# A change to a kernel

A Trainium2 kernel in raw Bass. Each change is traced through the code before it is run; then its result is given, and at the end why.

## The inputs

From the reference program:

~~~python
D_MODEL = 1024
BATCH = 1
SEQ = 256
DEPTH = 2
CTX_LEN = 256
GRID_W = 64
EPS = 1e-6
N_MOD = 6
HEAD_DIM = 64
ATTN_WIDTH = D_MODEL // 2
N_HEADS = ATTN_WIDTH // HEAD_DIM
N_KV_HEADS = 2
Q_PER_KV = N_HEADS // N_KV_HEADS
ROPE_THETA = 10000.0
ATTN_BLOCK = 128
SSD_WIDTH = D_MODEL - ATTN_WIDTH
SSD_HEAD_DIM = 64
SSD_HEADS = SSD_WIDTH // SSD_HEAD_DIM
SSD_GROUPS = 2
HEADS_PER_GROUP = SSD_HEADS // SSD_GROUPS
D_STATE = 128
CONV_WIDTH = 5
SSD_CHUNK = 128
D_FF = -(-8 * D_MODEL // (3 * 256)) * 256
Q_DIM = N_HEADS * HEAD_DIM
KV_DIM = N_KV_HEADS * HEAD_DIM
BC_DIM = SSD_GROUPS * D_STATE
XBC_DIM = SSD_WIDTH + 2 * BC_DIM
IN_DIM = Q_DIM + 2 * KV_DIM + SSD_WIDTH + XBC_DIM + SSD_HEADS
IN_SPLITS = (Q_DIM, Q_DIM + KV_DIM, Q_DIM + 2 * KV_DIM, Q_DIM + 2 * KV_DIM + SSD_WIDTH,
             Q_DIM + 2 * KV_DIM + SSD_WIDTH + XBC_DIM)
N_HEADS_2 = D_MODEL // HEAD_DIM
N_KV_HEADS_2 = 4
GROUP = N_HEADS_2 // N_KV_HEADS_2
RMS_EPS = 1e-6
NEG_INF = -1e30
def setup_inputs(seed=0):
    out = dict(first_inputs(seed))
    for name, value in second_inputs(seed + 1).items():
        if name != "x":
            out[name + "_2"] = value
    return out
def setup_inputs(seed=0):
    import zlib
    import numpy as np
    out = dict(_drawn_inputs(seed))
    spreads = {}
    factors = {'q_norm': 8.0,
     'k_norm': 8.0,
     'conv_b': 3.399,
     'd_skip': 2.742,
     'attn_gain_2': 3.714,
     'b_ada_2': 3.697,
     'kv_gain_2': 8.0,
     'b_kv_ada_2': 8.0,
     'cmp_pe_k_2': 5.642}
    for name, (base, spread) in spreads.items():
        noise = np.random.default_rng([zlib.crc32(name.encode()), seed]).standard_normal(out[name].shape)
        drawn = base * np.exp(spread * noise) if base else spread * noise
        out[name] = jnp.asarray(drawn.astype(out[name].dtype))
    for name, factor in factors.items():
        out[name] = (out[name] * factor).astype(out[name].dtype)
    return out
~~~

## The kernel

This version passes the check below. Parts that the changes do not touch are left out, as marked.

~~~python
import math
import numpy as np
import concourse.bass as bass
from concourse import mybir
F32 = mybir.dt.float32
I32 = mybir.dt.int32
U32 = mybir.dt.uint32
F32R = mybir.dt.float32r
ALU = mybir.AluOpType
ACT = mybir.ActivationFunctionType
AX = mybir.AxisListType.X
P = 128
# ... lines 13 to 20 left out
LAT, CTX = 0, 1
# ... lines 22 to 35 left out
    def now(self):
        return (self.sem, self.n)
    def wait(self, *marks):
        for sem, value in marks:
            if value > self.met.get(sem.name, 0):
                self.e.wait_ge(sem, value)
                self.met[sem.name] = value
    def op(self, f, *a, after=(), **k):
        self.wait(*after, self.now())
        return self.free(f, *a, **k)
    def put(self, f, *a, after=(), **k):
        self.wait(*after)
        return self.free(f, *a, **k)
    def free(self, f, *a, **k):
        f(*a, **k).then_inc(self.sem, 1)
        self.n += 1
        return self.now()
# ... lines 53 to 55 left out
def bc(ap, axis, n):
    shape = list(ap.shape)
    return ap.unsqueeze(axis).broadcast_to(shape[:axis] + [n] + shape[axis:])
def constants():
    p = np.arange(P)
    tri = (p[:, None] <= p[None, :]).astype(np.float32)
    c = {"ident": np.eye(P, dtype=np.float32), "ones": np.ones((P, P), np.float32)}
    c["tri"] = np.stack([tri, tri.T], 1)
# ... lines 64 to 70 left out
    c["inv"] = np.broadcast_to(inv.astype(np.float32), (P, 32)).copy()
# ... lines 72 to 77 left out
    c["iota"] = np.broadcast_to(np.arange(P, dtype=np.float32), (P, P)).copy()
# ... lines 79 to 81 left out
def build(nc, i, out):
    sp = Engine(nc, nc.sync, "s_sp")
    pe = Engine(nc, nc.tensor, "s_pe")
    ve = Engine(nc, nc.vector, "s_ve")
# ... lines 86 to 91 left out
    def sb_r(name, shape):
        buf = sb(name, shape)
        start = nc.sbuf_base - 4 * int(np.prod(shape[1:]))
        views[buf.name] = nc.alloc_sbuf_tensor_at(name + "_r", shape, F32R, offset=start)
        return buf
    def one_pass(ap):
        return bass.AP(tensor=views[ap.tensor.name], offset=ap.offset, ap=ap.ap)
# ... lines 99 to 103 left out
    arena = sb_r("arena", [P, 11904])
    work = sb_r("work", [P, 3072])
    wide = sb_r("wide", [P, 5216])
# ... lines 107 to 111 left out
    XT = sb_r("XT", [P, KD, T])
    scratch = sb_r("scratch", [P, 2 * D])
    xn, tmp = scratch[:, 0:D], scratch[:, D:2 * D]
    cat = sb_r("cat", [P, NT, D])
    prow = sb("prow", [P, 2, D])
    grow = sb("grow", [P, 2, D])
    w_slots = [Slot(nc, f"s_w{s}", sb_r(f"wslot{s}", [P, 4096])) for s in range(2)]
    d_slots = [Slot(nc, f"s_d{s}", sb_r(f"dslot{s}", [P, 2048])) for s in range(2)]
    ring = {"w": 0, "d": 0}
    psum = nc.alloc_psum_tensor("psum", [P, 8, 512], F32)
    bank_free = [[] for _ in range(8)]
# ... lines 123 to 150 left out
    param(const["ident"][:], nc.inline_tensor(arrays["ident"], name="k_ident").ap())
    ident, ones = const["ident"], const["ones"]
    tri = const["tri"][:].rearrange("p (d i) -> p d i", d=2)
# ... lines 154 to 156 left out
    gcol = sb("gcol", [P, 9, KD])
    gains = [("norm_mix_pre", 0), ("norm_mix_pre", 1), ("norm_ffn_pre", 0), ("norm_ffn_pre", 1),
             ("attn_gain_2", 0), ("attn_gain_2", 1), ("ffn_gain_2", 0), ("ffn_gain_2", 1), ("kv_gain_2", None)]
    for n, (name, l) in enumerate(gains):
        if l is None:
            param(gcol[:, n, :], i[name].rearrange("(p k) -> p k", k=KD))
        elif l == 0:
            param(gcol[:, n:n + 2, :], i[name].rearrange("l (p k) -> p l k", k=KD))
    posi = sb("posi", [P, NT], I32)
    qkn = sb("qkn", [P, 2, 2, HD])
    dtp = sb("dtp", [P, 2, 3, 2, 8])
    ssdn = sb("ssdn", [P, 512])
    wr = sb("wr", [P, KD, NEXP])
    w2 = sb("w2", [P, 2, 2, HD])
# ... lines 171 to 176 stand in the diff
    def ask_late_params():
        for l in range(2):
            late_param(tapsb[0:5, l, :], i["conv_w"][l])
            late_param(tapsb[5:6, l, :], i["conv_b"][l:l + 1])
        for l in range(2):
            late_param(qkn[:, l, 0, :], i["q_norm"][l].partition_broadcast(P))
            late_param(qkn[:, l, 1, :], i["k_norm"][l].partition_broadcast(P))
            for d, way in enumerate(("fwd", "bwd")):
                late_param(dtp[:, l, 0, d, :], i["dt_bias_" + way][l].partition_broadcast(P))
                late_param(dtp[:, l, 1, d, :], i["a_log_" + way][l].partition_broadcast(P))
            late_param(dtp[:, l, 2, 0, :], i["d_skip"][l].partition_broadcast(P))
        for name in arrays:
            if name not in ("sel", "ident"):
                late_param(const[name][:], nc.inline_tensor(arrays[name].reshape(P, -1), name="k_" + name).ap())
# ... lines 191 to 206 left out
    def bank_for_pe(b):
        pe.wait(*bank_free[b])
        return psum[:, b, :]
    def read_by(b, *marks):
        bank_free[b] = list(marks)
    def keep_busy(b, n):
        bk = bank_for_pe(b)
        for _ in range(n):
            t.matmul(bk[:, 0:256], ident[:], bc(ident[:], 1, 2), start=True, stop=True)
# ... lines 216 to 247 left out
    FIRST, MB = 8, 7
# ... lines 249 to 280 left out
    def store_gates(q, summed):
        (name, w, b, nt, first, m, gs), j = mod_tiles[q]
        u = q % 2
        if nt == 3 and j > 0:
            po.wait(summed)
# ... lines 286 to 291 left out
    def modulations():
        load_bias(0)
        fresh = True
        for q, ((name, w, b, nt, first, m, gs), j) in enumerate(mod_tiles):
# ... lines 296 to 298 left out
            for k in range(KD):
# ... lines 300 to 303 left out
                if fresh:
                    pe.wait(*bank_free[MB])
                ends = k == KD - 1 or n == last_half[0]
                for g in range(4):
                    mm = t.matmul(psum[32 * g:32 * g + 32, MB, :], cs[:, k, :], slot.ap[:, g * 512:(g + 1) * 512],
                                  start=fresh, stop=ends, tile_position=(0, 32 * g))
# ... lines 310 to 313 left out
                if ends:
                    summed = ve.op(v.tensor_tensor, stage[:, u], stage[:, u], psum[:, MB, :], ALU.add,
                                   after=[pe.now(), (s_bias[u], bias_n[u])])
                    read_by(MB, summed)
                yield ("half", n)
            store_gates(q, summed)
            if q > 0:
                yield ("sum", q)
            pe.wait(summed, params)
            nw = 4 * m
            for k in range(KD):
                for half in range(2):
                    turned = pe.free(t.matmul, psum[HD * half:HD * half + HD, MB, k * nw:(k + 1) * nw], stage[:, u, k:512:KD],
                                     sel[:, 0:8] if m == 2 else sel[:, 8:12], start=True, stop=True, tile_position=(0, HD * half))
            turned_out[u] = turned
            cols = psum[:, MB, 0:KD * nw].rearrange("p (k g s) -> p g s k", k=KD, g=4)
            for c, pair, which in {0: ((1, 0, 0), (0, 1, 0)), 1: ((1, 1, 1),), 2: ((0, 0, 1),)}[j]:
                for half in range(2):
                    part = slice(HD * half, HD * half + HD)
                    dst, src = col_of[name][part, which, :, c, :], cols[part, 2 * pair + half]
                    if c == 0:
                        ve.put(v.scalar_tensor_tensor, dst, src, 1.0, bc(gcol[part, gs[which], :], 1, m), ALU.add, ALU.mult,
# ... lines 336 to 359 left out
    def prepare(lates):
        for e in (pe, ve, ac, po):
            e.wait(lates)
        for l in range(2):
            bk = bank_for_pe(4 + l)
            for k in range(KD):
                turned = pe.free(t.transpose, bk[:, 6 * k:6 * k + 6], tapsb[0:6, l, k * P:(k + 1) * P], ident[0:6, 0:6])
            ve.put(v.tensor_copy, convp[:, l], bk[:, 0:48].rearrange("p (k j) -> p k j", j=6), after=[turned])
            read_by(4 + l, ve.now())
        bk = bank_for_pe(6)
        for n in range(2):
            turned = pe.free(t.transpose, bk[:, 16 * n:16 * n + 16], pe16[:, n, :], ident[0:16, 0:16])
        ve.put(v.tensor_copy, pe2[:], bk[:, 0:32].rearrange("p (a b) -> p a b", a=2), after=[turned])
        read_by(6, ve.now())
    def rotations():
# ... lines 375 to 384 left out
        ve.op(v.tensor_scalar, kk, kk, magic, None, ALU.subtract)
# ... lines 386 to 434 left out
        ac.op(a.activation, dst, m_, ACT.Sqrt, after=[ve.now()])
        ve.op(v.reciprocal, dst, dst, after=[ac.now()])
# ... lines 437 to 441 left out
    def products3(out_, hi, lo, w_hi, w_lo, start, stop):
        hi, lo, w_hi, w_lo = (one_pass(z) for z in (hi, lo, w_hi, w_lo))
# ... lines 444 to 446 left out
    def high(hi, src):
        return v.tensor_copy(one_pass(hi), src)
    def low(lo, src, hi):
        return v.tensor_tensor(one_pass(lo), src, one_pass(hi), ALU.subtract)
# ... lines 451 to 497 left out
    TB = 4
# ... lines 499 to 514 left out
    dts = at("dts", 29792, 512)[:].rearrange("p (n d t h) -> p n d t h", n=8, d=2, t=TB)
# ... lines 516 to 520 left out
    dec = at("dec", 4096, 2048)[:].rearrange("p (d h q) -> p d h q", d=2, h=8)
# ... lines 522 to 533 left out
        ac.op(a.activation, dst, m_, ACT.Sqrt, after=[ve.now()])
        ve.op(v.reciprocal, dst, dst, after=[ac.now()])
# ... lines 536 to 573 left out
    def dot(limit):
# ... lines 575 to 587 left out
        if k == KD - 1:
            gains_at = {"ada0": (4, 6), "kv": (8,), "ada1": (5, 7)}[name]
            summed = ve.op(v.tensor_tensor, column, column, dot_bias[:, n // KD, :], ALU.add)
            if which is None:
                po.wait(summed)
# ... lines 593 to 606 left out
        ve.op(v.reciprocal, dst, dst, after=[rooted])
# ... lines 608 to 615 left out
    def onward(s, tt, rows_, done, squared, gain, temp, sets, banks, ready, freed=(), t0=0, busy=0):
# ... lines 617 to 651 left out
        def lower(keep):
            while len(late) > keep:
                lo_, hi_, r_, w_, last = late.pop(0)
                mark = ve.put(low, lo_, lo_, hi_, after=[r_])
                if last:
                    ready[w_, t0 + tt] = mark
        for which, hi, lo in sets:
            c_ = cols_for[which]
            lower(0)
            for half in range(2):
                b, engine = banks[half], (ve, ac)[half]
                if which == sets[0][0]:
# ... lines 664 to 667 left out
                    for k in range(4):
                        turned[half] = pe.free(t.transpose, bk[:, k * P:(k + 1) * P], temp[:, 4 * half + k:D:KD], ident[:])
# ... lines 670 to 683 left out
                else:
                    rounded = ac.put(a.activation, one_pass(hi[:, ks]), lo[:, ks], ACT.Copy, after=[engine.now()])
# ... lines 686 to 689 left out
    def modulated(s, tt, temp, normed, which, hi, lo, banks, ready, t0, busy):
        c_, bks, halves, turned = cols_for[which], [], [slice(4 * half, 4 * half + 4) for half in range(2)], {}
        for half, b in enumerate(banks):
# ... lines 693 to 696 left out
            for k in range(4):
                turned[half] = pe.free(t.transpose, bks[half][:, k * P:(k + 1) * P], temp[:, 4 * half + k:D:KD], ident[:])
# ... lines 699 to 702 left out
        second = ac.put(a.activation, one_pass(hi[:, halves[1]]), lo[:, halves[1]], ACT.Copy, after=[of_act])
# ... lines 704 to 708 left out
        first = ac.put(a.activation, one_pass(hi[:, halves[0]]), lo[:, halves[0]], ACT.Copy, after=[of_dve])
        ve.put(low, lo[:, halves[1]], lo[:, halves[1]], hi[:, halves[1]], after=[second])
        yield "late"
        ready[which, t0 + tt] = ve.put(low, lo[:, halves[0]], lo[:, halves[0]], hi[:, halves[0]], after=[first])
# ... lines 713 to 720 left out
    def preload(function):
        loaded[0] += 1
        ac.put(a.activation, tables[:, loaded[0]:loaded[0] + 1], ident[:, 0:1], function)
    class Line:
        def __init__(self, wg, wu, wd, streams, his, slots, dots_, busy=(0, 0)):
# ... lines 726 to 730 left out
            self.w_there, self.d_there, self.w_low, self.d_low, self.high = {}, {}, {}, {}, {}
# ... lines 732 to 760 left out
        def high_w(self, n, half):
            if n < self.n:
                hi, raw = self.part(n, half)
                self.high[n, half] = ac.put(a.activation, one_pass(hi), raw, ACT.Copy,
                                            after=[self.w_there[n][half]] + ([self.hi_free] if self.hi_free else []) +
                                            ([self.up_[n - 2, 1]] if n >= 2 else []))
        def low_w(self, n, half):
            if n < self.n:
                hi, raw = self.part(n, half)
                self.w_low[n, half] = ve.put(low, raw, raw, hi, after=[self.high[n, half]])
        def d_hi(self, n):
            return ld_hi[1 if n == self.n - 1 else 0]
        def high_d(self, n):
            free = [s.reader for s in dot_slots] if n == self.n - 1 else [self.down_[n - 1] if n else self.up_[0, 1]]
            self.high[n] = ac.put(a.activation, one_pass(self.d_hi(n)[:]), d_slots[n % 2].ap[:], ACT.Copy,
                                  after=[self.d_there[n]] + free)
        def low_d(self, n):
            raw = d_slots[n % 2].ap[:]
            self.d_low[n] = ve.put(low, raw, raw, self.d_hi(n)[:], after=[self.high[n]])
# ... lines 780 to 802 left out
        def turn(self, n, tt):
            bk = bank_for_pe(6)
            pe.wait(self.hidden_[n, tt])
            for k in range(2):
                self.turn_[n, tt] = pe.free(t.transpose, bk[:, k * P:(k + 1) * P], lhb[:, tt, k:FCOL:2], ident[:])
        def split_h(self, n, tt):
            src = psum[:, 6, 0:256].rearrange("p (k q) -> p k q", k=2)
            hi, lo = (z[:, n % 2, :, tt * P:(tt + 1) * P] for z in (lhT, lhl))
            rounded = ve.put(high, hi, src, after=[self.turn_[n, tt]] + ([self.down_[n - 2]] if n >= 2 else []))
            self.h_split[n, tt] = ve.put(low, lo, src, hi, after=[rounded])
            read_by(6, self.h_split[n, tt])
        def downs(self, n, tts, groups=range(4)):
            first, last = n % self.per == 0, n % self.per == self.per - 1
            pe.wait(self.d_low[n])
            for tt in tts:
                pe.wait(self.h_split[n, tt])
                q = slice(tt * P, (tt + 1) * P)
                for k, h in [(g // 2, g % 2) for g in groups]:
                    bk = psum[:, 2 * tt + h, :]
                    if first and k == 0:
                        pe.wait(*bank_free[2 * tt + h])
# ... lines 824 to 828 left out
                self.summed[n // self.per, tt] = pe.now()
# ... lines 830 to 832 left out
        def run(self, streams, side, fetch_next, split_next, last_chain, waiting=None, root_first=False):
            self.streams, self.summed = streams, {}
# ... lines 835 to 913 left out
            chains = [last_chain(0, self.summed[p_, 0])]
# ... lines 915 to 931 left out
            return chains[0], last_chain(1, self.summed[p_, 1])
    def norm_ahead(ask):
        ss = st[:, 0:4]
        for t4 in range(TB):
# ... lines 936 to 938 left out
        for t4 in range(TB):
# ... lines 940 to 946 left out
            for half in range(2):
# ... lines 948 to 950 left out
                for k in range(4):
                    turned[t4] = pe.free(t.transpose, bk[:, k * P:(k + 1) * P], xb[:, 4 * half + k:D:KD], ident[:])
                read_by(b, ve.put(v.tensor_copy, xlo[:, 4 * half:4 * half + 4, q], bk.rearrange("p (k q) -> p k q", k=4),
                                  after=[turned[t4]]))
    def modulate_ahead(between_):
# ... lines 956 to 958 left out
        for k in range(KD):
# ... lines 960 to 965 left out
            rounded = ac.op(a.activation, one_pass(xhi[:, k]), xlo[:, k], ACT.Copy, after=[ve.now()])
            if late:
                marks.append(ve.put(low, xlo[:, k - 1], xlo[:, k - 1], xhi[:, k - 1], after=[late]))
# ... lines 969 to 974 left out
        marks.append(ve.put(low, xlo[:, KD - 1], xlo[:, KD - 1], xhi[:, KD - 1], after=[late]))
        return marks
    def joint_in(l):
# ... lines 978 to 1003 left out
        def split_tile(j):
            split_of[j] = []
            hi, tile = hi_of_tile(j), tile_of[j]
            for half in range(2):
                ks = slice(4 * half, 4 * half + 4)
                rounded = ac.put(a.activation, one_pass(hi[:, ks]), tile[:, ks], ACT.Copy, after=[landed[j][half]])
                split_of[j].append(ve.put(low, tile[:, ks], tile[:, ks], hi[:, ks], after=[rounded]))
        def split_first(half):
            hi, tile, ks = hi_of_tile(0), tile_of[0], slice(4 * half, 4 * half + 4)
            rounded = ac.put(a.activation, one_pass(hi[:, ks]), tile[:, ks], ACT.Copy, after=[landed[0][half]])
            yield
            split_of.setdefault(0, []).append(ve.put(low, tile[:, ks], tile[:, ks], hi[:, ks], after=[rounded]))
# ... lines 1016 to 1026 left out
        def turn_x(t4):
# ... lines 1028 to 1030 left out
            for b in range(4):
                turned = pe.free(t.transpose, bk[:, b * P:(b + 1) * P], xbcT[:, b, s, c0:c0 + P], ident[:])
            read_by(b_, ac.put(a.activation, xtok[:, t4, :], bk, ACT.Copy, after=[turned]))
        def turn_b(s):
# ... lines 1035 to 1037 left out
            for n in range(4):
                c0 = 2 + (n // 2) * P
                turned = pe.free(t.transpose, bk[:, n * P:(n + 1) * P], xbcT[:, 4 + n % 2, s, c0:c0 + P], ident[:])
# ... lines 1041 to 1055 left out
        def weigh_q():
            ve.op(v.tensor_tensor, q4, q4, bc(qss.rearrange("p (t h) -> p t h", h=8), 3, HD), ALU.mult)
            ve.op(v.tensor_tensor, q4, q4, bc(bc(qkn[:, l, 0, :], 1, 8), 1, TB - first), ALU.mult)
        def turn_rope(d, o, heads):
            cos, sin = axial[:, :, 0, :], axial[:, :, 1, :]
            ve.op(v.tensor_tensor, o[:, :, :, 0:32], d[:, :, :, 32:64], bc(sin[:, :, 0:32], 2, heads), ALU.mult)
            ve.op(v.tensor_tensor, o[:, :, :, 32:64], d[:, :, :, 0:32], bc(sin[:, :, 32:64], 2, heads), ALU.mult)
            ve.op(v.tensor_tensor, d, d, bc(cos, 2, heads), ALU.mult)
            ve.op(v.tensor_tensor, d, d, o, ALU.add)
        def norm_k():
# ... lines 1066 to 1072 left out
            ve.op(v.tensor_tensor, k4, k4, bc(kss.rearrange("p (t g) -> p t g", g=2), 3, HD), ALU.mult)
            ve.op(v.tensor_tensor, k4, k4, bc(bc(qkn[:, l, 1, :], 1, 2), 1, TB), ALU.mult)
# ... lines 1075 to 1077 left out
        def turn_k():
            for g in range(2):
                bk = bank_for_pe(4 + g)
                pe.wait(ks_["dup"])
                for t4 in range(TB):
                    turned = pe.free(t.transpose, bk[:, t4 * P:(t4 + 1) * P], k_buffers[1][:, t4, g].rearrange("p a f -> p (a f)"),
                                     ident[:])
                read_by(4 + g, ac.put(a.activation, kT[:, g, :], bk, ACT.Copy, after=[turned]))
        def step_sizes():
            xx, e_, u_, ln, m_, dt, dtA, sp_ = (dts[:, n] for n in range(8))
            for d in range(2):
                ve.op(v.tensor_tensor, xx[:, d], kvd[:, :, 256:264], bc(dtp[:, l, 0, d, :], 1, TB), ALU.add,
# ... lines 1090 to 1092 left out
            ac.op(a.activation, e_, e_, ACT.Exp, after=[ve.now()])
            ve.op(v.tensor_scalar, u_, e_, 1.0, None, ALU.add, after=[ac.now()])
            ac.op(a.activation, ln, u_, ACT.Ln, after=[ve.now()])
            ve.op(v.tensor_scalar, u_, u_, 1.0, None, ALU.subtract, after=[ac.now()])
# ... lines 1097 to 1104 left out
            for d in range(2):
                ve.op(v.tensor_tensor, dtA[:, d], dt[:, d], bc(dtp[:, l, 1, d, :], 1, TB), ALU.mult)
# ... lines 1107 to 1127 left out
        def first_layer(j, p_):
# ... lines 1129 to 1150 left out
            elif j == KV:
# ... lines 1152 to 1159 left out
                if p_ == 3:
                    ac.op(a.activation, dtp[:, :, 1], dtp[:, :, 1], ACT.Exp)
# ... lines 1162 to 1263 left out
    def turn_q(first):
        for t4 in range(first, TB):
            b = t4 % 4
            bk = bank_for_pe(b)
            for j in range(4):
                turned = pe.free(t.transpose, bk[:, j * P:(j + 1) * P], qd[:, t4, j * P:(j + 1) * P], ident[:])
# ... lines 1270 to 1274 left out
    def attend(first, cat4, scan_over):
# ... lines 1276 to 1279 left out
        def scores(u):
            t4, h0, nk = units[u]
            nj, g, buf = 512 // nk, h0 // 4, u % 2
            pe.wait(*bank_free[0], *bank_free[1])
# ... lines 1284 to 1292 left out
        def exponents(u):
# ... lines 1294 to 1297 left out
            for m_ in range(2 * nj):
                par_, jj = divmod(m_, nj)
                h = h0 + 2 * jj + par_
                exp_of[u] = ac.put(a.activation, Pj[:, buf, m_ * nk:(m_ + 1) * nk], bk[:, m_, :], ACT.Exp,
# ... lines 1302 to 1304 left out
        def turn(u, half):
# ... lines 1306 to 1309 left out
            for b in range(4):
                c0 = (4 * half + b) * P
                turned[u] = pe.free(t.transpose, bk[:, b * P:(b + 1) * P], Pj[:, buf, c0:c0 + P], ident[:])
# ... lines 1313 to 1318 left out
        def values(u, half):
            t4, h0, nk = units[u]
            nj, g, buf, nb = 512 // nk, h0 // 4, u % 2, nk // P
            if h0 == 0 and half == 0:
                pe.wait(*bank_free[3])
# ... lines 1324 to 1335 left out
            if h0 + 2 * nj == 8:
                inv = smsum[:, t4 % 2]
                ve.put(v.reciprocal, inv, inv, after=[pv_of[u], exp_of[u]])
                outs[t4] = ve.op(v.tensor_tensor, cat4[:, t4, 0:512].rearrange("p (h f) -> p h f", f=HD),
                                 psum[:, 3, :].rearrange("p (h f) -> p h f", f=HD), bc(inv, 2, HD), ALU.mult)
# ... lines 1341 to 1345 left out
            if 1 <= u <= len(units):
                turn(u - 1, 0)
                yield
                turn(u - 1, 1)
            if u < len(units):
                exponents(u)
                yield
            if u >= 2:
                values(u - 2, 0)
                values(u - 2, 1)
                yield
    def scan(l, first, cat4):
        pl = nc.gpsimd
# ... lines 1359 to 1374 stand in the diff
            for m_ in range(4):
                tt, g = m_ // 2, m_ % 2
                c0 = 2 + tt * P
                scored = pe.free(t.matmul, bk[:, m_ * P:(m_ + 1) * P], xbcT[:, 4 + g, n, c0:c0 + P],
                                 xbcT[:, 6 + g, n, c0:c0 + P], start=True, stop=True)
# ... lines 1380 to 1385 stand in the diff
        place = {(1, 0): 0, (0, 1): 1, (2, 0): 2, (3, 1): 3, (3, 0): 4, (2, 1): 5}
        used, state_there = {}, {}
        def heads(ap):
            return ap.rearrange("p (h f) -> p h f", f=HD)
        for n, (d, t4) in enumerate(chain):
            xb = xde[:, n % 2]
            ready = po.put(pl.tensor_tensor, heads(xb), heads(xtok[:, t4]), bc(wde[:, d, t4, :], 2, HD), ALU.mult,
                           after=[weighed] + ([used[n - 2]] if n >= 2 else []))
            b = 4 + n % 3
            bk = bank_for_pe(b)
            pe.wait(ready)
            for g in range(2):
                used[n] = pe.free(t.matmul, bk[:, g * 256:(g + 1) * 256], btok[:, t4, g * P:(g + 1) * P],
                                  xb[:, g * 256:(g + 1) * 256], start=True, stop=True)
            dst = hin[:, place[after_[d, t4], d]]
            if (t4, d) in place:
                ve.put(v.tensor_tensor, heads(dst), heads(hin[:, place[t4, d]]), bc(cd[:, d, t4, :], 2, HD), ALU.mult,
                       after=[grown, ve.now()])
                ve.op(v.tensor_tensor, dst, dst, bk, ALU.add, after=[used[n]])
            else:
                ve.put(v.tensor_copy, dst, bk, after=[used[n]])
            state_there[after_[d, t4], d] = ve.now()
            read_by(b, ve.now())
            yield
        masked, added = None, None
        for t4 in range(first, TB):
            s, c0 = t4 // 2, 2 + (t4 % 2) * P
            y = cat4[:, t4, 512:1024]
            for d in range(2):
                po.put(pl.tensor_tensor, smm[:, d], smat[:, t4], bc(tri[:, d, :], 1, 2), ALU.mult,
                       after=[kept] + ([masked] if masked else []))
            po.wait(*([used["y"]] if "y" in used else []))
            for d in range(2):
                po.put(pl.tensor_tensor, heads(xdt[:, d]), heads(xtok[:, t4]), bc(dt[:, d, t4, :], 2, HD), ALU.mult)
            fed = po.put(pl.tensor_tensor, heads(y), heads(xtok[:, t4]), bc(dtp[:, l, 2, 0, :], 2, HD), ALU.mult)
            decayed, shifted = {}, None
# ... lines 1422 to 1439 stand in the diff
                   dec[:, 0].rearrange("p (g h) q -> p g h q", g=2), bc(smm[:, 0], 2, 4), ALU.mult,
                   after=[decayed[0], fed])
            ways = [d for d in range(2) if (t4, d) in place]
            pe.wait(*bank_free[4], *bank_free[5])
            pe.wait(*(state_there[t4, d] for d in ways))
            for d in ways:
                for g in range(2):
                    carried = pe.free(t.matmul, psum[:, 4 + d, g * 256:(g + 1) * 256], xbcT[:, 6 + g, s, c0:c0 + P],
                                      hin[:, place[t4, d], g * 256:(g + 1) * 256], start=True, stop=True)
            d0, d1 = ways[0], ways[-1] + 1
            ve.put(v.tensor_tensor, th[:, d0:d1].rearrange("p d (h f) -> p d h f", f=HD),
                   psum[:, 4 + d0:4 + d1, :].rearrange("p d (h f) -> p d h f", f=HD), bc(ea[:, d0:d1, t4, :], 3, HD), ALU.mult,
                   after=[carried, grown] + ([added] if added else []))
            for b in (4, 5):
# ... lines 1454 to 1456 left out
            masked = ve.put(v.tensor_tensor, dec[:, 1].rearrange("p (g h) q -> p g h q", g=2),
                            dec[:, 1].rearrange("p (g h) q -> p g h q", g=2), bc(smm[:, 1], 2, 4), ALU.mult, after=[decayed[1]])
# ... lines 1459 to 1461 left out
            for h in range(8):
                for d in range(2):
                    mm = t.matmul(o[:, h * HD:(h + 1) * HD], dec[:, d, h, :], xdt[:, d, h * HD:(h + 1) * HD],
# ... lines 1465 to 1467 left out
            used["y"] = pe.now()
            ve.put(v.tensor_tensor, y, y, o, ALU.add, after=[used["y"], added])
# ... lines 1470 to 1477 left out
        ve.op(v.reciprocal, root, root, after=[rooted])
# ... lines 1479 to 1482 left out
        for t4 in range(first, TB):
# ... lines 1484 to 1522 left out
    def joint_out(l, cat4, keep, fetched, line, ready):
# ... lines 1524 to 1543 left out
        def high_part(j, half):
            ks = slice(4 * half, 4 * half + 4)
            return ac.put(a.activation, one_pass(his[j][:, ks]), parts[j][half], ACT.Copy, after=[landed[j][half]])
        def low_part(j, half, rounded):
            ks = slice(4 * half, 4 * half + 4)
            w_low[j, half] = ve.put(low, parts[j][half], parts[j][half], his[j][:, ks], after=[rounded])
        def split(j, half):
            low_part(j, half, high_part(j, half))
        def turn_cat(t4):
            for half in range(2):
                b = 4 + 2 * (t4 % 2) + half
                bk = bank_for_pe(b)
                for k in range(4):
                    turned = pe.free(t.transpose, bk[:, k * P:(k + 1) * P], cat4[:, t4, 4 * half + k:D:KD], ident[:])
                part = (slice(0, P), slice(4 * half, 4 * half + 4), slice(t4 * P, (t4 + 1) * P))
                src = bk.rearrange("p (k q) -> p k q", k=4)
                rounded = ac.put(a.activation, one_pass(xhi[part]), src, ACT.Copy, after=[turned])
                cat_split[t4] = ve.put(low, xlo[part], src, xhi[part], after=[rounded])
                read_by(b, cat_split[t4])
        def piece(j, t4, between=None):
# ... lines 1564 to 1699 left out
    class Weights:
        def __init__(self, tiles, his, order, now=True, place=None, follows=None):
# ... lines 1702 to 1727 left out
        def split(self, j, free=(), halves=(0, 1)):
# ... lines 1729 to 1738 left out
            for half in halves:
                rounded = ac.put(a.activation, one_pass(hi[half]), parts[half], ACT.Copy, after=[landed[half]] + list(free))
                marks.append(ve.put(low, parts[half], parts[half], hi[half], after=[rounded]))
# ... lines 1742 to 1768 left out
    def rope_both(d, o, heads, after, tiles=slice(0, NT)):
        cos, sin = rope2[:, tiles, 0, :], rope2[:, tiles, 1, :]
        ve.op(v.tensor_tensor, o[:, :, :, 0:32], d[:, :, :, 32:64], bc(sin[:, :, 0:32], 2, heads), ALU.mult, after=after)
        ve.op(v.tensor_tensor, o[:, :, :, 32:64], d[:, :, :, 0:32], bc(sin[:, :, 32:64], 2, heads), ALU.mult)
        ve.op(v.tensor_tensor, d, d, bc(cos, 2, heads), ALU.mult)
        return ve.op(v.tensor_tensor, d, d, o, ALU.add)
    def pairs_T(src, dst, b, n, after):
        bk = bank_for_pe(b)
        pe.wait(after)
        for j in range(n):
            turned = pe.free(t.transpose, bk[:, j * P:(j + 1) * P], src(j), ident[:])
# ... lines 1780 to 1785 left out
    def attend2(units, qTp, kTd, vals, mask, finish, aside, wanted, tail, busy=None):
        exp_of, turned, copied, pv_of, outs, group, ready = {}, {}, {}, {}, {}, {}, {}
        def scores(u):
# ... lines 1789 to 1791 left out
            pe.wait(*bank_free[b0], *bank_free[b0 + 1], *wanted(u))
# ... lines 1793 to 1800 left out
            masked = ve.put(v.tensor_tensor, bk[:, :, k0:nk], bk[:, :, k0:nk], bc(bias[:, k0:nk], 1, m_), ALU.add,
# ... lines 1802 to 1808 left out
        def exponents(u):
# ... lines 1810 to 1812 left out
            sums = sm2[:, group[br, tt, h0 // 8] % 4]
            ac.wait(*ready[u], *([turned[u - 2]] if u >= 2 else []))
            for n in range(2 * nj):
                par_, jj = divmod(n, nj)
                h = h0 + 2 * jj + par_
                exp_of[u] = ac.put(a.activation, Pk[:, buf, n * nk:(n + 1) * nk], bk[:, n, :], ACT.Exp, bias=mx[:, n:n + 1],
                                   scale=0.125, accum_out=sums[:, h % 8:h % 8 + 1])
            for b in (b0, b0 + 1):
                read_by(b, exp_of[u])
        def turn(u, half):
# ... lines 1823 to 1825 left out
            for b in range(4):
                c0 = (4 * half + b) * P
                turned[u] = pe.free(t.transpose, bk[:, b * P:(b + 1) * P], Pk[:, buf, c0:c0 + P], ident[:])
# ... lines 1829 to 1831 left out
        def values(u):
            br, tt, h0, nk = units[u]
            nj, buf, nb = 512 // nk, u % 2, nk // P
            if h0 % 8 == 0:
                pe.wait(*bank_free[6])
# ... lines 1837 to 1872 left out
    class OutProduct:
        def __init__(self, finished):
            self.finished, self.x_split = finished, {}
        def turn_cat(self, tt, banks):
            for half in range(2):
                bk = bank_for_pe(banks[half])
                pe.wait(self.finished[tt])
                for k in range(4):
                    turned = pe.free(t.transpose, bk[:, k * P:(k + 1) * P], cat[:, tt, 4 * half + k:D:KD], ident[:])
                part = (slice(0, P), slice(4 * half, 4 * half + 4), slice(tt * P, (tt + 1) * P))
                src = bk.rearrange("p (k q) -> p k q", k=4)
                rounded = ac.put(a.activation, one_pass(xh_a[part]), src, ACT.Copy, after=[turned])
                self.x_split[tt] = ve.put(low, xl_a[part], src, xh_a[part], after=[rounded])
# ... lines 1886 to 1915 left out
    def sparse_attention(a_in, there, chains, orders, line, ready):
# ... lines 1917 to 1938 left out
        def index_scores(tt):
# ... lines 1940 to 1942 left out
            for r0 in range(0, 8, 2 * nj):
                u = got.setdefault("rounds", 0) % 2
                got["rounds"] += 1
                pe.wait(*bank_free[4], *bank_free[5], got["iq", tt], got["ik", tt])
# ... lines 1947 to 1951 left out
                lifted = ac.put(a.activation, rel[:, u], psum[:, 4:6, :].rearrange("p b n -> p (b n)"), ACT.Relu,
                                after=[qk, got["summed", u]] if ("summed", u) in got else [qk])
# ... lines 1954 to 1963 left out
                got["summed", u] = ve.now()
# ... lines 1965 to 2034 left out
        preload(ACT.Exp)
# ... lines 2036 to 2038 left out
        def finish(br, tt, h0, o, inv):
            finished[tt] = ve.op(v.tensor_tensor, cat[:, tt, h0 * HD:(h0 + 8) * HD].rearrange("p (h f) -> p h f", f=HD), o,
                                 bc(inv, 2, HD), ALU.mult)
# ... lines 2042 to 2098 left out
    def native_attention(b_in, there, chains, orders):
# ... lines 2100 to 2123 left out
        def windows(n):
            for t2 in range(NT):
                bk = bank_for_pe(4 + t2)
                pe.wait(got["dup"])
                for h in range(4):
                    turned = pe.free(t.transpose, bk[:, h * P:(h + 1) * P], kdupb[:, t2, h].rearrange("p a f -> p (a f)"),
                                     ident[:])
# ... lines 2131 to 2159 left out
        def hidden_T():
            bk = bank_for_pe(6)
            pe.wait(got["act"])
            for c in range(2):
                turned = pe.free(t.transpose, bk[:, c * 60:(c + 1) * 60], hid[0:60, c * P:(c + 1) * P], ident[0:60, 0:60])
# ... lines 2165 to 2177 left out
        def compressed_values():
            bk = bank_for_pe(7)
            pe.wait(got["hidT"])
            for q in range(4):
                for g in range(4):
                    for c in range(2):
                        mark = pe.free(t.matmul, bk[32 * q:32 * q + NCMP, g * HD:(g + 1) * HD],
                                       hidT[:, c, g * NCMP:(g + 1) * NCMP], w2[:, 1, c, :], start=(c == 0), stop=(c == 1),
                                       tile_position=(0, 32 * q))
# ... lines 2187 to 2201 left out
        def gates():
            ac.put(a.activation, gcf, projq[:, :, 1024:IN3], ACT.Exp, scale=-1.0, after=[kept[GT, 0], kept[GT, 1]])
# ... lines 2204 to 2207 left out
        def block_scores():
            ve.op(v.memset, pcf, 0.0)
            pe.wait(got["qT", 0], got["qT", 1], got["kc"], *bank_free[4], *bank_free[5])
# ... lines 2211 to 2216 left out
            for b in range(2):
                ve.op(v.tensor_tensor, of_bank[:, b, :, :, 0:NCMP], psum[:, 4 + b, 0:240].rearrange("p (t h n) -> p t h n", t=NT, h=8),
                      bc(cmpmask[:, :, 0, :], 2, 8), ALU.add, after=[scored])
                read_by(4 + b, ve.now())
            ve.op(v.tensor_reduce, cmx[:, 0], rows15, AX, ALU.max)
            ve.op(v.tensor_tensor, rows15, rows15, bc(cmx[:, 0], 2, NCMP), ALU.subtract)
            ac.op(a.activation, rows15, rows15, ACT.Exp, scale=0.125, after=[ve.now()])
            ve.op(v.tensor_reduce, cmx[:, 1], rows15, AX, ALU.add, after=[ac.now()])
            for b in range(2):
                part = of_bank[:, b, :, :, 0:NCMP]
                ve.op(v.tensor_tensor, part, part, bc(cmpmask[:, :, 1, :], 2, 8), ALU.mult)
# ... lines 2228 to 2230 left out
            got["weighed"] = ve.op(v.tensor_tensor, rows15, rows15, bc(cmx[:, 1], 2, NCMP), ALU.mult)
        def block_values():
            for tt in range(NT):
                bk = bank_for_pe(6)
                pe.wait(got["weighed"])
                for g in range(4):
                    c0 = (16 * tt + 4 * g) * 32
                    turned = pe.free(t.transpose, bk[:, g * P:(g + 1) * P], pcf[:, c0:c0 + P], ident[:])
# ... lines 2239 to 2302 left out
        def finish(br, tt, h0, o, inv):
            ve.op(v.tensor_tensor, inv, inv, gcf[:, tt, 3 * h0 + 1 + br:3 * h0 + br + 23:3], ALU.mult)
            ve.op(v.tensor_tensor, bth.rearrange("p (h f) -> p h f", f=HD), o, bc(inv, 2, HD), ALU.mult)
# ... lines 2306 to 2330 left out
    def tail_of(ready, sets, gain, t0=0, rms=True):
        def last_chain(tt, summed):
            rows_ = psum[:, 2 * tt:2 * tt + 2, :].rearrange("p b n -> p (b n)")
            squared = squares(tt, lambda h: psum[:, 2 * tt + h, :], lambda h: ysb[:, tt, h * 512:(h + 1) * 512],
                              (summed, summed)) if rms else None
            return onward(LAT, tt, rows_, (summed, summed), squared, gain(), ysb[:, tt, :], sets(tt), (2 * tt, 2 * tt + 1), ready,
# ... lines 2337 to 2360 left out
    def beside_first():
# ... lines 2362 to 2374 left out
        for tt in range(NT):
            for h in range(2):
                b, summed = 2 * tt + h, line.summed[0, tt]
                ac.put(a.activation, ysb[:, tt, h * 512:(h + 1) * 512], psum[:, b, :], ACT.Copy, after=[summed])
                ctx_squares[tt] = ac.op(a.activation, junk, psum[:, b, :], ACT.Square, accum_out=st[:, 50 + b:51 + b], after=[summed])
# ... lines 2380 to 2417 left out
    orders = [w_slots.index(line.slots[u]) for u in (1, 0)] + [2]
# ... lines 2419 to 2469 left out
    def used(c, g):
# ... lines 2471 to 2510 left out
    onehot2 = sb_r("onehot2", [P, NT, 2, P])
    xf = [(XTe.rearrange("p k q -> p (k q)"), at("xf_lo0", 19072, D)[:]), (at("xf_hi1", 27360, D)[:], at("xf_lo1", 28384, D)[:]),
          (arena[:, 8960:9984], xf_third)]
    xf = [tuple(z.rearrange("p (k q) -> p k q", k=KD) for z in pair) for pair in xf]
# ... lines 2515 to 2517 left out
        bk = bank_for_pe(6 + tt)
# ... lines 2519 to 2558 left out
        bk, bt = bank_for_pe(6), bank_for_pe(7)
# ... lines 2560 to 2584 left out
        ve.put(v.memset, moe_y, 0.0, after=[pe.now()])
# ... lines 2586 to 2624 left out
    def moe_first():
        v_low, v_h, v_tr, v_ev, v_one, v_gated, v_scat, v_sum, v_xl, v_yl = (
            nc.alloc_semaphore("s_qv" + n) for n in ("low", "h", "tr", "ev", "one", "gated", "scat", "sum", "xl", "yl"))
        a_high, a_silu, a_yexp, a_xh = (nc.alloc_semaphore("s_qa" + n) for n in ("high", "silu", "yexp", "xh"))
# ... lines 2629 to 2638 left out
        def high_part(c, g, half):
# ... lines 2640 to 2644 left out
            a.activation(one_pass(hi_of(c, g, half)), raw(c, g, half), ACT.Copy).then_inc(a_high, 1)
        def low_part(c, g, half):
            v.wait_ge(a_high, 2 * place_of[c, g] + half + 1)
            low(raw(c, g, half), raw(c, g, half), hi_of(c, g, half)).then_inc(v_low, 1)
# ... lines 2649 to 2663 left out
        def gate_of(g):
            a.wait_ge(q_use, used(GATE, g))
# ... lines 2666 to 2668 left out
        def hidden(g):
            v.wait_ge(a_silu, g + 1)
            v.wait_ge(q_use, used(UP, g))
# ... lines 2672 to 2681 left out
        def split_h(g):
            v.wait_ge(p_tr, g + 1)
            if g >= 1:
                v.wait_ge(q_use, used(DOWN, g - 1))
            src = psum[:, 4, :].rearrange("p (k q) -> p k q", k=4)
            high(hT4, src).then_inc(v_tr, 1)
            v.wait_ge(v_tr, g + 1)
            low(hl4, src, hT4).then_inc(v_ev, 1)
# ... lines 2690 to 2705 left out
        def pick(p):
# ... lines 2707 to 2715 left out
        def gather_rows(p, r):
# ... lines 2717 to 2720 left out
            else:
                pe.wait(*bank_free[bank])
# ... lines 2723 to 2736 left out
        def split_x_high(p, r):
            a.wait_ge(p_xsum, 4 * p + r + 1)
            if p > 0:
                a.wait_ge(q_use, used(UP, per * (2 * p - 1) - 1))
# ... lines 2741 to 2775 left out
        def rows_out(e):
# ... lines 2777 to 2779 left out
            for h in range(2):
                a.wait_ge(q_use, used(DOWN, per * (e + 1) - 1) - (1 - h if e == NEXP - 1 else 0))
                a.activation(one_pass(yhi[:, h * 512:(h + 1) * 512]), psum[:, h, :], ACT.Copy, scale=gslot).then_inc(a_yexp, 1)
        def rows_low(e):
            if e > 0:
                v.wait_ge(p_back, 4 * e)
            for h in range(2):
                v.wait_ge(a_yexp, 2 * e + h + 1)
                v.scalar_tensor_tensor(one_pass(ylo[h]), psum[:, h, :], gslot, one_pass(yhi[:, h * 512:(h + 1) * 512]), ALU.mult,
                                       ALU.subtract).then_inc(v_yl, 1)
        def back(e, h, tt):
            return 2 + tt if (e, h) == (NEXP - 1, 1) else 6 + tt
        def scatter(e, h):
# ... lines 2793 to 2800 left out
            for tt in range(NT):
                t.matmul(psum[:, back(e, h, tt), :], one_pass(scat[:, tt, :]), one_pass(ylo[h]), start=False, stop=True).then_inc(
# ... lines 2803 to 2891 left out
        def last_rows(h, tt):
# ... lines 2893 to 2896 left out
            summed = ve.op(v.tensor_tensor, x[:, LAT, tt, cols], x[:, LAT, tt, cols], ring4[0][:, part], ALU.add)
# ... lines 2898 to 2945 left out
    def moe(c):
# ... lines 2947 to 2953 left out
        def run(e):
# ... lines 2955 to 2968 left out
            def split_w(i_, u):
# ... lines 2970 to 2972 left out
                high(w_hi[u], lo).then_inc(fs["wh"], 1)
                v.wait_ge(fs["wh"], e * (steps - 1) + i_ + base["wh"])
                low(lo, lo, w_hi[u]).then_inc(fs["wl"], 1)
            def split_d(i_, u):
                v.wait_ge(ds[u].sem, landed(dn_, 16, u, i_))
                v.wait_ge(fs["dn"], at("dn", i_, -1))
                high(d_hi[u], ds[u].ap[:]).then_inc(fs["dh"], 1)
                v.wait_ge(fs["dh"], at("dh", i_, 1))
                low(ds[u].ap[:], ds[u].ap[:], d_hi[u]).then_inc(fs["dl"], 1)
# ... lines 2982 to 3013 left out
            def turn(i_, u):
# ... lines 3015 to 3022 left out
                high(hT1[:, u], src).then_inc(fs["eh"], 1)
                v.wait_ge(fs["eh"], at("eh", i_, 1))
                low(hl1[:, u], src, hT1[:, u]).then_inc(fs["ev"], 1)
# ... lines 3026 to 3036 left out
            def step(i_, u, ahead_=True):
# ... lines 3038 to 3045 left out
                elif isinstance(i_, int):
                    v.wait_ge(fs["xte"], of("xte", 2, 2))
                    high(xe_hi, XTe[:, 4:8]).then_inc(fs["xh"], 1)
                    v.wait_ge(fs["xh"], of("xh", 1, 1))
                    low(xe_lo, XTe[:, 4:8], xe_hi).then_inc(fs["xl"], 1)
# ... lines 3051 to 3188 left out
~~~

## The check

Each version is built for the chip and then run in the instruction-level simulator with its race detector on. The run must end, and the outputs must be finite and agree with the reference within bounds. A version can fail by a data race, a semaphore race, a deadlock, NaN or inf, wrong values, a read of memory that it has not written, or a refusal by the build. The simulator fills memory that was never written with NaN and refuses most reads of bytes that still belong to an earlier tile.

## Change 1, to the kernel above

~~~diff
--- before.py
+++ after.py
@@ -171,6 +171,7 @@
     pe16 = sb("pe16", [16, 2, P])
     convp = sb("convp", [P, 2, KD, 6])
     st = sb("st", [P, 64])
+    pick = sb_r("pick", [P, 128])[:].rearrange("p (s j) -> p s j", s=2)
     rope2 = sb("rope2", [P, NT, 2, HD])
     pe2 = sb("pe2", [P, 2, 16])
     tapsb = prow
@@ -1359,16 +1360,23 @@
         dt, dtA = dts[:, 5], dts[:, 6]
         flat = dts.rearrange("p n d t h -> p n (d t h)")
         acum, tot, ea, cd, dte, wde = (dts[:, n] for n in (0, 1, 2, 3, 4, 7))
+        sums = dts[:, 0:2].rearrange("p n d t h -> p (n d t h)")
+        if l == 0:
+            ve.put(v.tensor_tensor, one_pass(pick[:, 0]), ident[:, 0:64], ident[:, 64:128], ALU.add)
+            ve.put(v.tensor_scalar, one_pass(pick[:, 1]), one_pass(pick[:, 0]), -1.0, None, ALU.mult, after=[ve.now()])
         bk = bank_for_pe(6)
         for d in range(2):
             pe.free(t.matmul, bk[:, 32 * d:32 * d + 32], tri[:, d, :], flat[:, 6, 32 * d:32 * d + 32], start=True, stop=True)
         summed = pe.free(t.matmul, bk[:, 64:128], ones[:], flat[:, 6, :], start=True, stop=True)
-        ve.put(v.tensor_copy, dts[:, 0:2].rearrange("p n d t h -> p (n d t h)"), bk[:, 0:128], after=[summed])
-        read_by(6, ve.now())
+        ve.put(v.tensor_copy, sums, bk[:, 0:128], after=[summed])
+        for g in range(4):
+            d = g % 2
+            across = pe.free(t.matmul, psum[32 * g:32 * g + 32, 6, 128:256], flat[:, 6, 32 * d:32 * d + 32], tri[:, d, :],
+                             start=True, stop=True, tile_position=(0, 32 * g))
         ve.op(v.tensor_tensor, dte, tot, acum, ALU.subtract)
         ac.put(a.activation, dte, dte, ACT.Exp, after=[ve.now()])
         grown = ac.put(a.activation, dts[:, 2:4].rearrange("p n d t h -> p (n d t h)"),
-                       dts[:, 0:2].rearrange("p n d t h -> p (n d t h)"), ACT.Exp)
+                       sums, ACT.Exp)
         weighed = ve.put(v.tensor_tensor, wde, dt, dte, ALU.mult, after=[grown])
         for n in range(first // 2, 2):
             bk = bank_for_pe(4 + n)
@@ -1380,6 +1388,9 @@
             kept = ac.put(a.activation, smat[:, 2 * n:2 * n + 2], bk.rearrange("p (t g q) -> p t g q", t=2, g=2), ACT.Copy,
                           after=[scored])
             read_by(4 + n, kept)
+        ve.put(high, sums, psum[:, 6, 128:256], after=[across, grown])
+        sums_there = ve.op(low, sums[64:128], psum[64:128, 6, 128:256], sums[64:128])
+        read_by(6, sums_there)
         yield
         chain = [(0, 0), (1, 1), (0, 1), (1, 0), (0, 2), (1, 3)]
         after_ = {(0, 0): 1, (0, 1): 2, (0, 2): 3, (1, 1): 0, (1, 0): 3, (1, 3): 2}
@@ -1422,18 +1433,22 @@
             def decay(d):
                 decayed[d] = ac.put(a.activation, dec[:, d], dec[:, d], ACT.Exp, after=[shifted])
             for d in range(2):
-                pe.wait(*bank_free[4], *bank_free[5])
+                pe.wait(*bank_free[4], *bank_free[5], sums_there)
+                row = 32 * d + 8 * t4
+                for b in range(2):
+                    t.matmul(psum[:, 4 + b, :], one_pass(sums), one_pass(bc(pick[:, 1, row + 4 * b:row + 4 * b + 4], 2, P)),
+                             start=True, stop=False)
                 for h in range(8):
                     spread = pe.free(t.matmul, psum[:, 4 + h // 4, (h % 4) * P:(h % 4 + 1) * P],
-                                     dtA[:, d, t4, h:h + 1].broadcast_to([P, P]), tri[:, d, :], start=True, stop=True)
-                pair = psum[:, 4:6, :].rearrange("p b (h q) -> p (b h) q", q=P)
-                ve.put(v.tensor_tensor, dec[:, d], pair, bc(acum[:, d, t4, :], 2, P), ALU.subtract,
-                       after=[spread] + ([used["y"]] if "y" in used else []))
-                for b in (4, 5):
-                    read_by(b, ve.now())
+                                     one_pass(pick[:, 0, row + h:row + h + 1].broadcast_to([P, P])), one_pass(sums),
+                                     start=False, stop=True)
                 if d == 1:
                     decay(0)
-                shifted = ve.op(v.tensor_scalar, dec[:, d], dec[:, d], 0.0, None, ALU.min)
+                pair = psum[:, 4:6, :].rearrange("p b (h q) -> p (b h) q", q=P)
+                shifted = ve.put(v.tensor_scalar, dec[:, d], pair, 0.0, None, ALU.min,
+                                 after=[spread] + ([used["y"]] if "y" in used else []))
+                for b in (4, 5):
+                    read_by(b, shifted)
                 yield
             decay(1)
             ve.put(v.tensor_tensor, dec[:, 0].rearrange("p (g h) q -> p g h q", g=2),
~~~

### Trace

1. Hunks in order.
- Hunk 1: new SBUF buffer `pick`, 128 fp32 per partition (512 bytes), with an F32R view through `sb_r`, seen as `[P, 2, 64]`.
- Hunk 2: `sums` names `dts[:, 0:2]` as 128 columns. For `l == 0` two Vector writes fill `pick`. The copy of bank 6 columns 0:128 stays, but its `read_by(6, ve.now())` goes. Four matmuls `across` write bank 6 columns 128:256, one per quadrant. `grown` only changes its spelling.
- Hunk 3: `high` writes all of `sums` from bank 6 columns 128:256, `low` writes partitions 64:128, and `read_by(6, sums_there)` follows.
- Hunk 4: per `d`, two start matmuls and eight accumulating ones in banks 4 and 5. The subtraction by `acum` goes, and the minimum reads PSUM directly.

2. `pick`, values and names. `pick[p,0,j] = ident[p,j] + ident[p,64+j]`, which is 1 where p mod 64 = j. For j = 0 that is partitions 0 and 64, for j = 63 partitions 63 and 127. `pick[:,1]` is its negative, written after `ve.now()` of the first write. The view is registered by `sb_r`, and the AP keeps its offset and steps. `def pick(p)` in `moe_first` is local to that function. Both halves are written in layer 0 under the F32R view before any PE read, since PE waits `sums_there`, a later count on the same Vector semaphore. This closes.

3. `across`, values. g = 0: stationary `flat[:, 6, 0:32]`, moving `tri[:, 0, :]`, output partitions 0:32. g = 1: columns 32:64, `tri[:, 1, :]`, partitions 32:64. g = 2 repeats g = 0 at 64:96, and g = 3 repeats g = 1 at 96:128. So partition r and partition r + 64 both hold A[r, q], the running sum of column r in the (d, t, h) order. The output starts at partition 32g and the tile position is (0, 32g), which agree. Output is 128 fp32 columns inside one bank.

4. Do the `start=True` flags of `across` harm columns 0:128? The PSUM page of the Trainium skill states that the first matmul of a group clears bits over bank and quadrant and leaves data alone. Nothing accumulates onto columns 0:128 later, so the stored numbers are safe from the flag itself.

5. Order inside bank 6. The PE stream is: two matmuls for columns 0:64, then `summed = pe.free(...)` for 64:128, then the four `across` matmuls by `pe.free`, which holds no wait. The Vector stream has `ve.put(v.tensor_copy, sums, bk[:, 0:128], after=[summed])`. Let PE count be N at `summed`. Vector may start its copy at N, over partitions 0:127 of bank 6. PE at N goes straight to N+1 (quadrant 0), N+2, N+3 and N+4 (quadrant 3), all in bank 6. Is there a wait on PE for the copy? Between `summed` and the loop the printed hunk has only the Vector copy line; no `pe.wait` and no second `bank_for_pe(6)`. The first `bank_for_pe(6)` stood before the copy existed, so it cannot cover it. The old code recorded the copy in `bank_free[6]` and did not write the bank again here; the new code writes it at once.

6. Do disjoint columns (0:128 read, 128:256 written) save it? The same PSUM page states that a TensorE write together with a Vector read in one bank and quadrant is a collision whatever the columns, raised as an error and not arbitrated, with wrong reader data. The copy covers all four quadrants, and each `across` matmul hits one of them. Nothing orders the copy and the matmuls, so they can also meet in time. It happens in both layers. This is a PSUM bank conflict that nothing orders.

7. Overwrite of `sums`. `acum` and `tot` are read by the `dte` subtraction on Vector, then by the Exp `grown` on Scalar. `high` waits `across` and `grown`; `grown` follows the `dte` Exp, whose wait covers the subtraction. `low` goes through `ve.op`, so it waits for `high`. It reads PSUM partitions 64:128 and SBUF partitions 64:128, one PSUM input only. After it partitions 0:64 hold the rounded part and 64:128 the remainder. The printed scan lines no longer read `acum` after this. Whether `at` registers an F32R view for `dts` is in lines left out; other `at` buffers such as `xf_lo0` are evidently split through `one_pass`.

8. Values in banks 4 and 5. For d = 0, t4 = 0: row = 0. b = 0: moving `pick[:,1,0:4]` spread to `[P,4,128]`, 512 columns, gives -A[c, m] at partition m, column (c, q). Then h = 0 adds the picked row of `sums`, A[0, q], on columns 0:128. Result A(q) - A(m), as the removed subtraction gave. Middle trip d = 1, t4 = 1: row 40, h = 5 lands in bank 5 columns 128:256 and picks row 45. Last d = 1, t4 = 3: row 56, h = 7 picks row 63, in range. Each bank is started once across 512 columns before its four additions, and MATMULs complete in program order, so no bit is cleared mid-group.

9. Removed waits. `shifted` keeps `spread` and `used["y"]`, and both banks are marked by `shifted`, so the next `d` waits for the read. `decay(0)` at d = 1 uses `shifted` from d = 0, which wrote `dec[:, 0]`; the Vector write then issued goes to `dec[:, 1]`. `decay(1)` waits the newer mark. `dec[:, 0]` is rewritten next t4 behind `used["y"]`. These close. The growth of 512 bytes cannot be set against a total, because several buffers are in lines left out.

10. Weighing. The arithmetic of the change is sound, and the overwrites of `sums`, `pick` and `dec` are ordered. The unordered pair in bank 6, the Vector copy against the four `across` matmuls, is met on every schedule and in the first scan, before any output exists. The forecast is a race reported on PSUM bank 6; the remaining doubt is whether the check works by bank rather than by byte.

Verdict before the run: it fails with a data race (chance of passing: 22 in 100).

### Result

The version failed with a data race.

~~~text
PsumBankConflict: PSUM bank conflict (core 0): DVE READ(psum) and the earlier PE WRITE(psum) both use PSUM bank 6, partitions 0-31, and nothing orders them: the earlier instruction is PE instruction #717 and engine DVE is only synchronized with PE instructions through #716.
Prior Instruction I-1678 :  PE Matmult out=[dt.float32@psum_set+3200:[[4096, 32], [1, 128]]] in=[dt.float32@c_tri_set:[[256, 128], [1, 128]], dt.float32@dts_135_set+384:[[512, 128], [1, 32]]] start_tensor_calc=True stop_tensor_calc=True tile_size=(128, 32) tile_position=(0, 0)  update:S[s_pe]++1
Current Instruction I-1677 : DVE TensorCopy wait:S[s_pe]>=178 out=[dt.float32@dts_135_set:[[512, 128], [1, 128]]] in=[dt.float32@psum_set+3072:[[4096, 128], [1, 128]]]  update:S[s_ve]++1
~~~

## Trying a fix

Steps 5 and 6 found this fault. PE #717 (offset 3200, `tile_position=(0, 0)`) is the first `across`; the DVE TensorCopy at 3072, with `s_pe` at 178, reads bank 6. A repair must make PE wait for the copy before `across`; no other printed place repeats the slip.

~~~diff
--- before.py
+++ after.py
@@ -1370,4 +1370,5 @@
         summed = pe.free(t.matmul, bk[:, 64:128], ones[:], flat[:, 6, :], start=True, stop=True)
         ve.put(v.tensor_copy, sums, bk[:, 0:128], after=[summed])
+        pe.wait(ve.now())
         for g in range(4):
             d = g % 2
~~~

The wait places all four `across` matmuls after the copy that reads bank 6. The copy waits only for `summed`, issued earlier, so no cycle arises, and no count or buffer changes. The later `high` and `low` reads already follow `across`. The remaining risk is a second fault hidden behind this one, most likely in the split `sums` or the accumulation in banks 4 and 5; the trace found both sound. Chance of passing: 84 in 100.

The patched version stopped with an error in the simulator.

~~~text
RuntimeError: I-1905: start=False matmul into psum outside an open accumulation group in that PSUM bank (none started, already stopped, or the data belongs to another group): missing start=True?
~~~

### A second try, on top of the first

The bank 6 conflict is gone, and a fault it hid shows. The message names only I-1905, a `start=False` matmul with no open group in its bank. In the `d` loop one `start=True, stop=False` matmul opens all 512 columns of bank 4 and one of bank 5. Then h = 0 adds to columns 0:128 of bank 4 with `start=False, stop=True`, which stops that group. The h = 1 matmul, also `start=False`, reaches the same bank after the stop, so I-1905 is likely that one; h = 2 and 3, and 5 to 7 in bank 5, repeat the slip. Step 8 checked cleared bits but not the stops. Each addition needs its own open group. Starting each head on its own 128 columns gives that, and leaves every column closed when Vector reads. A stop on h = 3 and 7 alone would close 512 columns through 128.

~~~diff
--- before.py
+++ after.py
@@ -1437,8 +1437,7 @@
                 pe.wait(*bank_free[4], *bank_free[5], sums_there)
                 row = 32 * d + 8 * t4
-                for b in range(2):
-                    t.matmul(psum[:, 4 + b, :], one_pass(sums), one_pass(bc(pick[:, 1, row + 4 * b:row + 4 * b + 4], 2, P)),
-                             start=True, stop=False)
                 for h in range(8):
+                    t.matmul(psum[:, 4 + h // 4, (h % 4) * P:(h % 4 + 1) * P], one_pass(sums),
+                             one_pass(pick[:, 1, row + h:row + h + 1].broadcast_to([P, P])), start=True, stop=False)
                     spread = pe.free(t.matmul, psum[:, 4 + h // 4, (h % 4) * P:(h % 4 + 1) * P],
                                      one_pass(pick[:, 0, row + h:row + h + 1].broadcast_to([P, P])), one_pass(sums),
~~~

Every addition now follows a start on exactly its own columns, and a later start in the bank clears bits but keeps the finished heads' data, as the eight starts of the old code did. The values stay A(q) - A(m), and `spread` is still the last PE mark. The matmuls rise from ten to sixteen per `d`, with no new waits or space. What remains is a numerical bound or a third hidden fault. Chance of passing: 86 in 100.

The patched version passed the check.

The runs confirm both repairs: the first removed the conflict, the second the group error; nothing ran on a chip. The first is cured; the second try meets a rule of the check alone. "A repair must make PE wait for the copy before `across`" is too strong: the copy could instead have waited for the last `across`. "Each addition needs its own open group" is too strong as well: by the message, a `start=False` matmul needs a group still open in its bank. The patch gives up the overlap of the copy with `across`, and the two 512-column starts per `d`, now eight of 128. That I-1905 is h = 1 stays unconfirmed.

## Why change 1 failed

The deciding rule, from the message and the PSUM page, goes by bank and partitions, not bytes. In the old scan the next printed matmul into bank 6 comes in the `chain` loop, after `bank_for_pe(b)`, and `read_by(6, ve.now())` made that call wait for the copy.

The second fault has its own rule, from the simulator's message: a `start=False` matmul is refused where its bank has no open group, and a `stop=True` closes one. The old code met it because each head had its own `start=True, stop=True` matmul.

A chip would be harmed by the first (not run): the same page measures this overlap as `PSUM_COLLISION`, status 1004, with mostly wrong data for the reader. The page measures no effect of the stop flag, so the second is a rule of the check, and the has_written bits would have let the eight additions accumulate.

The trace in hindsight. The forecast was right. Step 5 decided it by finding no PE wait, and step 6 supplied the bank and quadrant rule. Step 10 left open "whether the check works by bank rather than by byte"; the result settles it, since columns 0:128 and 128:256 were reported. Step 8 followed the starts and the cleared bits but not the `stop=True` on each of the eight additions, so the trace did not foresee the error that came once the conflict was gone; the patched version had to mend both. Steps 7 and 9 name left-out lines, the F32R view of `dts` and the space total, and the finding rests on neither.

To carry over. When a change adds matmuls into a PSUM bank whose earlier columns another engine is still to copy out, check that the copy waits for the last of them or that PE waits for the copy; disjoint columns in one bank and quadrant do not separate them. Where several matmuls add into one opened bank and quadrant, check also that no stop precedes a later addition unless a new start has opened a group there again.
